# A change to a kernel

A Trainium2 kernel in Tile for eight cores. Each change is traced through the code before it is run; then its result is given, and at the end why.

## The inputs

From the reference program:

~~~python
D_MODEL = 1024
BATCH = 1
SEQ = 2048
DEPTH = 1
HEAD_DIM = 64
N_HEADS_A = 8
N_KV_A = 2
N_HEADS_B = 8
D_A = N_HEADS_A * HEAD_DIM
D_KV_A = N_KV_A * HEAD_DIM
D_B = N_HEADS_B * HEAD_DIM
D_MIX = D_A + D_B
D_IN = D_A + 2 * D_KV_A + 3 * D_B
D_FF = 4 * D_MODEL
D_PLE = 256
GRID_W = 64
ROPE_THETA = 10000.0
ROPE_HALF = HEAD_DIM // 2
Q_BLOCK = 128
DILATED_PATTERNS = ((128, 1), (512, 4), (2048, 16))
N_BUCKETS = 32
MAX_DISTANCE = 1024
EPS = 1e-6
NEG_BIG = -1e30
kernel_name = "hymba_axial_gqa_dilated_swa_encoder_layer"
_drawn_inputs = setup_float32
def setup_float32(seed: int = 0) -> dict:
    key = jax.random.key(0)
    ks = jax.random.split(key, 20)
    nrm = lambda k, shape, scale: jax.random.normal(k, shape, jnp.float32) * scale
    gain = lambda k, shape: 1.0 + 0.05 * jax.random.normal(k, shape, jnp.float32)
    return {
        "x": nrm(ks[0], (BATCH, SEQ, D_MODEL), 1.0),
        "p": nrm(ks[1], (DEPTH, BATCH, SEQ, D_PLE), 1.0),
        "w_in": nrm(ks[2], (DEPTH, D_MODEL, D_IN), D_MODEL ** -0.5),
        "g_attn_pre": gain(ks[3], (DEPTH, D_MODEL)),
        "g_q": gain(ks[4], (DEPTH, HEAD_DIM)),
        "g_k": gain(ks[5], (DEPTH, HEAD_DIM)),
        "g_out_a": gain(ks[6], (DEPTH, D_A)),
        "g_out_b": gain(ks[7], (DEPTH, D_B)),
        "w_out": nrm(ks[8], (DEPTH, D_MIX, D_MODEL), D_MIX ** -0.5),
        "g_attn_post": gain(ks[9], (DEPTH, D_MODEL)),
        "rel_bias": nrm(ks[10], (N_BUCKETS, N_HEADS_B), 0.5),
        "g_mlp_pre": gain(ks[11], (DEPTH, D_MODEL)),
        "w_ff1": nrm(ks[12], (DEPTH, D_MODEL, D_FF), D_MODEL ** -0.5),
        "w_ff2": nrm(ks[13], (DEPTH, D_FF, D_MODEL), D_FF ** -0.5),
        "g_mlp_post": gain(ks[14], (DEPTH, D_MODEL)),
        "g_ple": gain(ks[15], (DEPTH, D_MODEL)),
        "w_ple_gate": nrm(ks[16], (DEPTH, D_MODEL, D_MODEL), D_MODEL ** -0.5),
        "w_ple_proj": nrm(ks[17], (DEPTH, D_PLE, D_MODEL), D_PLE ** -0.5),
    }
def setup_float32(seed=0):
    import zlib
    import numpy as np
    out = dict(_drawn_inputs(seed))
    spreads = {}
    factors = {'g_ple': 23.875}
    for name, (base, spread) in spreads.items():
        noise = np.random.default_rng([zlib.crc32(name.encode()), seed]).standard_normal(out[name].shape)
        drawn = base * np.exp(spread * noise) if base else spread * noise
        out[name] = __import__('jax').numpy.asarray(drawn.astype(out[name].dtype))
    for name, factor in factors.items():
        out[name] = (out[name] * factor).astype(out[name].dtype)
    return out
def setup_inputs():
    return {k: jnp.asarray(v).astype(jnp.bfloat16) for k, v in setup_float32(0).items()}
~~~

## The kernel

This version passes the check below. Parts that the changes do not touch are left out, as marked.

~~~python
import contextlib
import math
import ml_dtypes
import numpy as np
import concourse.bass as bass
from concourse import mybir
from concourse.libnrt import PhysicalAddress
from concourse.replica_groups import get_dma_mask_from_physical, logical_to_physical_core_id
BF = mybir.dt.bfloat16
F32 = mybir.dt.float32
ACT = mybir.ActivationFunctionType
ALU = mybir.AluOpType
AX = mybir.AxisListType
GROUPS = [list(range(8))]
EPS = 1e-6
def input_shard_spec():
    own = ("core_a", "core_b", "hbm")
    return {"x": (None, own, None), "p": (None, None, own, None)}
def _bucket(rel):
    rel = np.asarray(rel)
    n = np.abs(rel)
    f = np.float32
    large = 8 + (
        np.log(np.maximum(n, 8).astype(f) / f(8)) / f(math.log(1024 / 8)) * f(8)
    ).astype(np.int32)
    large = np.minimum(large, 15)
    return np.where(rel > 0, 16, 0) + np.where(n < 8, n, large)
def _bias_select():
    sel = np.zeros((32, 1024), np.float32)
    def put(col, d, w):
        if w:
            sel[_bucket(d), col] = w
    for i in range(383):
        d = 191 - i
# ... lines 35 to 38 left out
    for i in range(255):
        d = 127 - i
        if 16 < abs(d) <= 64:
            put(768 + i, 16 * d, 1)
    return sel
def _all_distances():
    d = np.arange(4096) - 2047
    return (_bucket(d)[None, :] == np.arange(32)[:, None]).astype(np.float32)
def _multiplicity():
    d = np.arange(3968)[None, :] - 1920 - np.arange(128)[:, None]
    n = np.abs(d)
    return ((n <= 64) * 1.0 + (n <= 256) * (d % 4 == 0) + (n <= 1024) * (d % 16 == 0)).astype(np.float32)
def _rope():
    t = np.arange(2048)
    inv = (10000.0 ** (-np.arange(16, dtype=np.float32) / 16)).astype(np.float32)
    ang = np.concatenate(
        [(t // 64)[:, None] * inv, (t % 64)[:, None] * inv], axis=-1
    ).astype(np.float32)
    tab = 8 * np.concatenate([np.cos(ang), np.sin(ang)], -1)
    tab = tab.reshape(16, 128, 64).transpose(1, 0, 2).reshape(128, 1024)
    return np.ascontiguousarray(tab).astype(ml_dtypes.bfloat16)
def kernel(tc, ins, outs):
    nc = tc.nc
    out = outs[0]
    x = ins["x"]
    dve, act, gps, pe, sp = nc.vector, nc.scalar, nc.gpsimd, nc.tensor, nc.sync
    c_ident = nc.inline_tensor(np.eye(128).astype(ml_dtypes.bfloat16), name="c_ident")
    c_sel = nc.inline_tensor(_bias_select().astype(ml_dtypes.bfloat16), name="c_sel")
# ... lines 67 to 70 left out
    T2 = range(2)
    with contextlib.ExitStack() as es:
        es.enter_context(tc.manual_schedule())
        const = es.enter_context(tc.tile_pool(name="const", bufs=1))
        ps = es.enter_context(tc.psum_pool(name="ps", bufs=1))
        dram = es.enter_context(tc.tile_pool(name="dram", bufs=1, space=bass.MemoryType.DRAM))
        small = es.enter_context(tc.tile_pool(name="small", bufs=4))
        ffw = es.enter_context(tc.tile_pool(name="ffw", bufs=1))
        def bank(tag, shape, dtype=F32):
            return ps.tile(shape, dtype, tag=tag, name=tag, bufs=1)
        def unit(shape, dtype=F32):
            return ps.tile(shape, dtype, tag="u", name="u", bufs=2)
        def w16(name):
            return ffw.tile([128, 8, 1024], BF, tag="w16", name=name, bufs=5)
        es_att = contextlib.ExitStack()
        att = es_att.enter_context(tc.tile_pool(name="att", bufs=1, side="right"))
        es_proj = contextlib.ExitStack()
        early = es_proj.enter_context(tc.tile_pool(name="early", bufs=1))
        work = es_proj.enter_context(tc.tile_pool(name="work", bufs=2))
        w_in = ins["w_in"][0].rearrange("(k p) c -> p k c", p=128)
        xo = const.tile([128, 2, 1024], BF, name="xo")
        for t in T2:
            sp.dma_start(out=xo[:, t, :], in_=x[0, 128 * t : 128 * t + 128, :])
        w_kv = early.tile([128, 8, 256], BF, name="w_kv")
        sp.dma_start(out=w_kv[:], in_=w_in[:, :, 512:768])
        gcol = const.tile([128, 3, 8], BF, name="gcol")
        act.dma_start(out=gcol[:, 2], in_=ins["g_attn_pre"][0].rearrange("(k p) -> p k", p=128))
        ident = const.tile([128, 128], BF, name="ident")
        act.dma_start(out=ident[:], in_=c_ident[:, :])
        pid = sp.partition_id()
        gqk = early.tile([128, 2, 64], BF, name="gqk")
        act.dma_start(out=gqk[:, 0], in_=ins["g_q"][0].partition_broadcast(128))
        act.dma_start(out=gqk[:, 1], in_=ins["g_k"][0].partition_broadcast(128))
        rown = early.tile([128, 2, 64], BF, name="rown")
        sp.dma_start(out=rown[:].rearrange("p t c -> p (t c)"), in_=c_rope[:, bass.ds(pid * 128, 128)])
        w_sb = early.tile([128, 8, 256], BF, name="w_sb")
        cols = [pid * 64, pid * 64 + 1792, pid * 64 + 768, pid * 64 + 1280]
        for j in T2:
            sp.dma_start(out=w_sb[:, :, j * 64 : j * 64 + 64], in_=w_in[:, :, bass.ds(cols[j], 64)])
        rope = early.tile([128, 16, 64], BF, name="rope")
        idle = early.tile([128, 512], BF, name="idle")
        dve.memset(idle[:], 0.0)
        def warm(n, cols):
            o = bank("b", [128, 512])
            for _ in range(n):
                pe.matmul(o[:, 0:cols], lhsT=idle[:, 0:128], rhs=idle[:, 0:cols], start=True, stop=True)
        warm(10, 512)
        eps1 = const.tile([128, 2], F32, name="eps1")
        dve.memset(eps1[:, 0:1], EPS)
        dve.memset(eps1[:, 1:2], 64 * EPS)
        mhalf = const.tile([128, 1], F32, name="mhalf")
        dve.memset(mhalf[:], -0.5)
        def rsqrt(dst, src, bias):
            act.activation(out=dst, in_=src, func=ACT.Ln, bias=bias)
            act.activation(out=dst, in_=dst, func=ACT.Exp, scale=-0.5)
        kv_all = att.tile([128, 8, 260], BF, name="kv_all")
        kbz = att.tile([128, 2048], BF, name="kbz")
        qkb = att.tile([128, 2048], BF, name="qkb")
        vb = att.tile([128, 16, 66], BF, name="vb")
        dve.memset(kbz[64:128, :], 0.0)
        dve.memset(vb[:, :, 64:66], 1.0)
        gpre = const.tile([128, 8], F32, name="gpre")
        dve.tensor_copy(out=gpre[:], in_=gcol[:, 2])
        def rope_tables(eng, t1, t2, src, which, n):
            g = gqk[:, which : which + 1, :]
            for h in T2:
                eng.tensor_mul(
                    out=t1[:, :, 32 * h : 32 * h + 32], in0=src[:, :, 0:32],
                    in1=g[:, :, 32 * h : 32 * h + 32].to_broadcast([128, n, 32]),
                )
            eng.tensor_mul(
                out=t2[:, :, 0:32], in0=src[:, :, 32:64], in1=gneg[:, which : which + 1, :].to_broadcast([128, n, 32])
            )
            eng.tensor_mul(out=t2[:, :, 32:64], in0=src[:, :, 32:64], in1=g[:, :, 0:32].to_broadcast([128, n, 32]))
        def norm_rope(v, t1, t2, shape, tag):
            sq = work.tile([128, *shape, 64], BF, name="sq" + tag)
            dve.tensor_mul(out=sq[:], in0=v, in1=v)
            s2 = small.tile([128, *shape], F32, name="s2" + tag)
# ... lines 149 to 151 left out
            a = work.tile([128, *shape, 64], BF, name="ra" + tag)
            b = work.tile([128, *shape, 64], BF, name="rb" + tag)
            e = (slice(None),) * (1 + len(shape))
            lo, hi = (*e, slice(0, 32)), (*e, slice(32, 64))
            dve.tensor_mul(out=a[:], in0=v, in1=t1)
            dve.tensor_mul(out=b[lo], in0=v[hi], in1=t2[lo])
            dve.tensor_mul(out=b[hi], in0=v[lo], in1=t2[hi])
            dve.tensor_add(out=a[:], in0=a[:], in1=b[:])
            dve.tensor_mul(out=v, in0=a[:], in1=s2[:].unsqueeze(len(shape) + 1).to_broadcast([128, *shape, 64]))
        xT_own = [[early.tile([128, 4, 128], BF, name=f"xT_own{t}{e}") for e in T2] for t in T2]
        xT_all = [[early.tile([128, 8, 4, 128], BF, name=f"xT_all{t}{e}") for e in T2] for t in T2]
        kv_own = early.tile([128, 8, 260], BF, name="kv_own")
        v_own = kv_own[:, :, 128:260].rearrange("p s (t c) -> p s t c", t=2)
        dve.memset(v_own[:, :, :, 64:66], 1.0)
        qds = [early.tile([128, 4, 192], BF, name=f"qd{i}") for i in T2]
        for qd in qds:
            gps.memset(qd[:], 0.0)
        kv = bank("a", [128, 2, 256])
        cc = es_proj.enter_context(
            tc.collective(
# ... lines 172 to 174 left out
        def gather_x(t, e):
            dst = xT_all[t][e][:].rearrange("p r k c -> p r (k c)")
            sem = cc.sems[2 * t + e]
            inc = cc.remote_dma_broadcast_einops(
                dst, xT_own[t][e][:].rearrange("p k c -> p (k c)"), remote_sem=sem, repeat="R p f -> S p R f"
            )
            cc.wait_inc(sem, inc, acquire=[dst])
        xn, tps = [], []
        for t in T2:
            xn.append(work.tile([128, 1024], BF, name="xn"))
            ss = small.tile([128, 1], F32, name="ss")
            act.activation(out=xn[t][:], in_=xo[:, t, :], func=ACT.Square, scale=1 / 32, accum_out=ss[:])
            rsqrt(ss[:], ss[:], eps1[:, 0:1])
            dve.tensor_scalar_mul(xn[t][:], xo[:, t, :], ss[:])
            tps.append([unit([128, 4, 128], BF) if t else bank("cd"[e], [128, 4, 128], BF) for e in T2])
            for k in range(8):
                pe.transpose(tps[t][k // 4][:, k % 4, :], xn[t][:, k * 128 : k * 128 + 128], ident[:])
            warm(3, 512)
            dve.tensor_tensor(
                out=xT_own[t][0][:], in0=tps[t][0][:], in1=gpre[:, 0:4].unsqueeze(2).to_broadcast([128, 4, 128]),
                op=ALU.mult,
            )
# ... lines 197 to 201 left out
            else:
                dve.tensor_tensor(
                    out=xT_own[t][1][:], in0=tps[t][1][:],
                    in1=gpre[:, 4:8].unsqueeze(2).to_broadcast([128, 4, 128]), op=ALU.mult,
                )
                gather_x(0, 0)
                gather_x(0, 1)
        sc_a = const.tile([128, 1], F32, name="sc_a")
        gmax = small.tile([128, 2], F32, name="gmax")
        dve.tensor_reduce(out=gmax[:], in_=gqk[:], axis=AX.X, op=ALU.max, apply_absolute_value=True)
        dve.tensor_mul(out=sc_a[:], in0=gmax[:, 0:1], in1=gmax[:, 1:2])
        dve.tensor_scalar(out=sc_a[:], in0=sc_a[:], scalar1=70 / 8, scalar2=0.125, op0=ALU.is_le, op1=ALU.mult)
        gneg = early.tile([128, 2, 32], BF, name="gneg")
        dve.tensor_scalar_mul(gneg[:], gqk[:, :, 32:64], -1.0)
        tk = early.tile([128, 2, 2, 64], BF, name="tk")
        rope_tables(dve, tk[:, 0], tk[:, 1], rown[:], 1, 2)
        t1q = early.tile([128, 16, 64], BF, name="t1q")
        t2q = early.tile([128, 16, 64], BF, name="t2q")
# ... lines 220 to 224 left out
        passed = dram.tile([1, 2], BF, name="passed")
        sp.dma_start(out=passed[:], in_=xT_own[0][1][0:1, 0, 0:2])
        sp.dma_start(out=rope[:].rearrange("p t c -> p (t c)"), in_=c_rope[:, :])
        for j in (2, 3):
            sp.dma_start(out=w_sb[:, :, j * 64 : j * 64 + 64], in_=w_in[:, :, bass.ds(cols[j], 64)])
        rb = early.tile([32, 1], BF, name="rb")
        sp.dma_start(out=rb[:], in_=ins["rel_bias"][:, bass.ds(pid, 1)])
        sel = early.tile([32, 1024], BF, name="sel")
        sp.dma_start(out=sel[:], in_=c_sel[:, :])
        warm(8, 512)
        kvs = work.tile([128, 2, 2, 64], BF, name="kvs", bufs=1)
# ... lines 236 to 238 left out
        norm_rope(
            kvs[:], tk[:, 0].unsqueeze(1).to_broadcast([128, 2, 2, 64]),
            tk[:, 1].unsqueeze(1).to_broadcast([128, 2, 2, 64]), [2, 2], "k",
        )
        for h in T2:
            act.copy(
                out=v_own[:, 4 * h : 4 * h + 4, :, 0:64],
                in_=kv[:, :, 128 + 64 * h : 192 + 64 * h].unsqueeze(1).to_broadcast([128, 4, 2, 64]),
            )
        for hh in T2:
            tkk = bank("bc"[hh], [128, 128], BF)
            pe.transpose(tkk[:], kvs[:, hh].rearrange("p t c -> p (t c)"), ident[:])
            (act.copy if hh else dve.tensor_copy)(
                out=kv_own[:, 4 * hh : 4 * hh + 4, 0:128], in_=tkk[:].unsqueeze(1).to_broadcast([128, 4, 128])
            )
        inc = cc.remote_dma_broadcast_einops(
# ... lines 255 to 260 left out
        ys = [const.tile([128, 8, 128], BF, name=f"ys{t}") for t in T2]
        yr = [const.tile([128, 8, 128], BF, name=f"yr{t}") for t in T2]
        vdram = dram.tile([2048, 66], BF, name="vdram")
        vdv = vdram[:].rearrange("(r t p) c -> t p r c", t=2, p=128)
        def project(g, tags):
            t, r0 = g // 2, 4 * (g % 2)
            xt = xT_all[t]
            tiles = slice(2 * r0 + t, 2 * r0 + t + 7, 2)
            st = {}
            def natural(k):
                if k == 0:
                    st["pq"] = bank(tags[0], [128, 4, 128])
                for j in range(4):
                    pe.matmul(
                        st["pq"][:, j, :], lhsT=xt[k // 4][:, r0 + j, k % 4, :], rhs=w_sb[:, k, 0:128],
                        start=k == 0 and j == 0, stop=False, skip_group_check=True,
                    )
                if k == 7:
                    q = qds[g % 2][:, :, 64:128]
                    dve.tensor_copy(out=q, in_=st["pq"][:, :, 0:64])
                    act.copy(out=vb[:, tiles, 0:64], in_=st["pq"][:, :, 64:128])
                    sp.dma_start(out=vdv[t][:, r0 : r0 + 4, :], in_=vb[:, tiles, :])
                    norm_rope(q, t1q[:, tiles], t2q[:, tiles], [4], "q")
            def transposed_proj(k):
                if k == 0:
                    st["pb"] = bank("a", [128, 4, 128])
                pe.matmul(
                    st["pb"][:].rearrange("p r c -> p (r c)"), lhsT=w_sb[:, k, 128:256],
                    rhs=xt[k // 4][:, r0 : r0 + 4, k % 4, :], start=k == 0, stop=k == 7,
                )
                if k == 7:
                    cols = qkb[:].rearrange("p (r t c) -> t p r c", r=8, t=2)[t][:, r0 : r0 + 4, :]
                    dve.tensor_copy(out=cols, in_=st["pb"][:])
                    dve.tensor_mul(out=sqb[:, 4 * g : 4 * g + 4], in0=cols, in1=cols)
                    sp.dma_start(
                        out=kbz[0:64, :].rearrange("p (r t c) -> t p r c", r=8, t=2)[t][:, r0 : r0 + 4, :],
                        in_=cols[64:128],
                    )
            def queries():
                tq = bank(tags[1], [128, 2, 4, 128], BF)
                for z in T2:
                    for j in range(4):
                        pe.transpose(tq[:, z, j, :], qds[g % 2][:, j, 64 - 64 * z : 192 - 64 * z], ident[:])
                qas[g] = att.tile([128, 2, 4, 128], BF, name="qa", bufs=4)
                dve.tensor_copy(out=qas[g][:], in_=tq[:])
            return (
                [lambda k=k: natural(k) for k in range(8)], [lambda k=k: transposed_proj(k) for k in range(8)], [queries]
            )
        LAG = 2
        pipe = []
        def step(scores, weights, *fill):
            scores()
            pipe.append(weights)
            if len(pipe) > LAG:
                pipe.pop(0)()
            for f in fill:
                f()
        def drain(*fill):
            pipe.pop(0)()
            for f in fill:
                f()
        def mixer_a(g):
            t, r0 = g // 2, 4 * (g % 2)
            st = {}
            def scores(kp):
                s = unit([128, 2, 512])
                for e in T2:
                    pe.matmul(
                        s[:, e, :], lhsT=kv_all[:, kp, 0:128],
                        rhs=qas[g][:, e].rearrange("p a c -> p (a c)"), start=True, stop=True,
                    )
                st[kp] = att.tile([128, 2, 512], BF, name="pt", bufs=3)
                act.activation(out=st[kp][:], in_=s[:], func=ACT.Exp, scale=sc_a[:, 0:1])
            def weights(kp):
                if kp == 0:
                    st["o"] = bank("cd"[g % 2], [128, 4, 66])
                oa = st["o"]
                for e in T2:
                    j = 2 * kp + e
                    for i in range(4):
                        pe.matmul(
                            oa[:, i, 0:65], lhsT=st[kp][:, e, 128 * i : 128 * i + 128], rhs=kv_all[:, kp, 128 + 66 * e : 193 + 66 * e],
                            start=j == 0 and i == 0, stop=False, skip_group_check=True,
                        )
                if kp == 7:
                    rd = small.tile([128, 4], F32, name="rda")
                    dve.reciprocal(out=rd[:], in_=oa[:, :, 64])
                    y = ys[t][:, r0 : r0 + 4, 0:64]
                    if t:
                        dve.tensor_scalar_mul(rd[:], rd[:], safe[:, 0:1])
                    dve.tensor_mul(out=y, in0=oa[:, :, 0:64], in1=rd[:].unsqueeze(2).to_broadcast([128, 4, 64]))
                    if t:
                        dve.tensor_add(out=y, in0=y, in1=ya_safe[:, r0 : r0 + 4])
            return [((lambda k=k: scores(k)), (lambda k=k: weights(k))) for k in range(8)]
        half = early.tile([128, 2], BF, name="half")
        gps.memset(half[:], 0.0)
        gps.memset(half[0:64, 0:1], 1.0)
        gps.memset(half[64:128, 1:2], 1.0)
        sqb = w_kv[:].rearrange("p k (a c) -> p (k a) c", a=2)
        sc_b = const.tile([128, 1], F32, name="sc_b")
        safe = const.tile([128, 1], F32, name="safe")
        unsafe = const.tile([1, 1], mybir.dt.int32, name="unsafe")
        n2max = small.tile([128, 2], BF, name="n2max")
        lim = small.tile([128, 2], F32, name="lim")
        def norms_b():
            n2 = bank("b", [128, 16, 2])
            for j in range(16):
                pe.matmul(n2[:, j, :], lhsT=sqb[:, j, :], rhs=half[:], start=True, stop=True)
            dve.tensor_reduce(out=n2max[:], in_=n2[:].rearrange("p j s -> p s j"), axis=AX.X, op=ALU.max)
        def bound_b():
            m = bank("b", [128, 3, 128])
            for i in T2:
                pe.matmul(
                    m[:, i, :], lhsT=n2max[:, i : i + 1].to_broadcast([128, 128]), rhs=ident[:], start=True, stop=True
                )
            pe.matmul(
                m[:, 2, 0:32], lhsT=rb[:].to_broadcast([32, 128]), rhs=ident[0:32, 0:32], start=True, stop=True
            )
            bmax = small.tile([128, 1], F32, name="bmax")
            dve.tensor_reduce(out=lim[:], in_=m[:, 0:2, :], axis=AX.X, op=ALU.max)
            dve.tensor_reduce(
                out=bmax[:], in_=m[:, 2, 0:32], axis=AX.X, op=ALU.max, apply_absolute_value=True
            )
            dve.tensor_mul(out=sc_b[:], in0=lim[:, 0:1], in1=lim[:, 1:2])
            dve.tensor_scalar(
                out=sc_b[:], in0=sc_b[:], scalar1=float((8 * 50) ** 2), scalar2=0.125, op0=ALU.is_le, op1=ALU.mult
            )
            dve.scalar_tensor_tensor(sc_b[:], bmax[:], 20.0, sc_b[:], ALU.is_le, ALU.mult)
            dve.tensor_scalar(out=safe[:], in0=sc_a[:], scalar1=sc_b[:, 0:1], scalar2=64.0, op0=ALU.mult, op1=ALU.mult)
            dve.tensor_scalar(
                out=unsafe[:], in0=safe[0:1, :], scalar1=-1.0, scalar2=1.0, op0=ALU.mult, op1=ALU.add
            )
        qas = [None] * 4
        p0, p1, p2, p3 = project(0, "bc"), project(1, "dd"), project(2, "bd"), project(3, "bb")
        for f in p0[0] + p0[1] + p1[0] + p0[2]:
            f()
        eb = early.tile([32, 1], BF, name="eb")
        dve.tensor_scalar_min(eb[:], rb[:], 20.0)
        act.activation(out=eb[:], in_=eb[:], func=ACT.Exp)
        mrow = rope[:].rearrange("p a b -> p (a b)")
        mp = unit([128, 1024])
        for hh in T2:
            pe.matmul(
                mp[:, hh * 512 : hh * 512 + 512], lhsT=eb[:].to_broadcast([32, 128]), rhs=sel[:, hh * 512 : hh * 512 + 512],
                start=True, stop=True,
            )
        dve.tensor_copy(out=mrow, in_=mp[:])
        mdram = dram.tile([128, 1024], BF, name="mdram")
        bdram = dram.tile([128, 4096], BF, name="bdram")
        sp.dma_start(out=mdram[:], in_=mrow)
        m1 = att.tile([128, 4, 256], BF, name="m1")
        m2 = att.tile([128, 4, 256], BF, name="m2")
        m3 = att.tile([128, 128], BF, name="m3")
        md = mdram[:]
        sp.dma_start(out=m1[:], in_=bass.AP(md.tensor, md.offset + 127, [[1023, 128], [0, 4], [1, 256]]))
        sp.dma_start(out=m2[:], in_=bass.AP(md.tensor, md.offset + 384 + 127, [[1023, 128], [0, 4], [1, 256]]))
        sp.dma_start(out=m3[:], in_=bass.AP(md.tensor, md.offset + 768 + 127, [[1023, 128], [1, 128]]))
        w_out = w16("w_out")
        wo = ins["w_out"][0]
        sp.dma_start(out=w_out[0:64], in_=wo[0:512, :].rearrange("(h p) d -> p h d", p=64))
        sp.dma_start(out=w_out[64:128], in_=wo[512:1024, :].rearrange("(h p) d -> p h d", p=64))
        f1 = ins["w_ff1"][0].rearrange("(k p) f -> p k f", p=128)
        w_ff1 = []
        def load_ff1(c):
            w_ff1.append(w16("w_ff1"))
            for e in T2:
                sp.dma_start(
                    out=w_ff1[c][:, 4 * e : 4 * e + 4, :], in_=f1[:, 4 * e : 4 * e + 4, c * 1024 : c * 1024 + 1024]
                )
        fill = p1[1] + p1[2] + p2[0] + p2[1] + p2[2] + p3[0] + p3[1] + p3[2] + [norms_b, bound_b]
        a0, a1 = mixer_a(0), mixer_a(1)
        for n, u in enumerate(a0 + a1[:4]):
            step(*u, *fill[4 * n : 4 * n + 4])
        es_proj.close()
        es_b = contextlib.ExitStack()
        attb = es_b.enter_context(tc.tile_pool(name="attb", bufs=1, side="right"))
        v2 = attb.tile([128, 4, 4, 66], BF, name="v2")
        v3 = attb.tile([128, 16, 66], BF, name="v3")
        vv = vdram[:].rearrange("(j p r) c -> r p j c", p=128, r=4)
        for rr in range(4):
            sp.dma_start(out=v2[:, rr], in_=vv[rr])
        sp.dma_start(out=v3[:], in_=vdram[:].rearrange("(p r) c -> p r c", r=16))
        go = const.tile([128, 8], BF, name="go")
        sp.dma_start(out=go[0:64], in_=ins["g_out_a"][0].rearrange("(h p) -> p h", p=64))
        sp.dma_start(out=go[64:128], in_=ins["g_out_b"][0].rearrange("(h p) -> p h", p=64))
        sp.dma_start(out=gcol[:, 0], in_=ins["g_mlp_pre"][0].rearrange("(k p) -> p k", p=128))
        sp.dma_start(out=gcol[:, 1], in_=ins["g_ple"][0].rearrange("(k p) -> p k", p=128))
        grow = const.tile([128, 2, 1024], BF, name="grow")
        sp.dma_start(out=grow[:, 0], in_=ins["g_attn_post"][0].partition_broadcast(128))
        sp.dma_start(out=grow[:, 1], in_=ins["g_mlp_post"][0].partition_broadcast(128))
        for c in range(3):
            load_ff1(c)
        for u in a1[4:]:
            step(*u)
        ob = []
        started = [False] * 4
        def pv(v, pt, lo, n, step):
            if not ob:
                ob.extend(bank(t, [65, 512]) for t in "abcd")
            c0 = 0
            while c0 < n:
                t0 = lo + c0 * step
                b = t0 // 512
                m = min(n - c0, -(-((b + 1) * 512 - t0) // step))
                o = t0 - 512 * b
                pe.matmul(
                    ob[b][:, o : o + (m - 1) * step + 1 : step], lhsT=v, rhs=pt[:, c0 : c0 + m],
                    start=not started[b], stop=False, skip_group_check=True,
                )
                started[b] = True
                c0 += m
        def band(k_of, q_of, v_of, n_of, m, step_):
            lim = [n_of(j) for j in range(4)]
            st = {}
            def scores():
                s = unit([128, 4, 256])
                pt = st["pt"] = att.tile([128, 4, 256], BF, name="pt", bufs=3)
                for j, (a0, a1) in enumerate(lim):
                    q0 = q_of(j) + step_ * a0
                    pe.matmul(
                        s[:, j, a0:a1], lhsT=kbz[:, k_of(j) : k_of(j) + 127 * step_ + 1 : step_],
                        rhs=qkb[:, q0 : q0 + step_ * (a1 - a0 - 1) + 1 : step_], start=True, stop=True,
                    )
                f = slice(lim[0][0], 768 + lim[3][1])
                sf, pf, mf = (z[:].rearrange("p a b -> p (a b)") for z in (s, pt, m))
                act.activation(out=pf[:, f], in_=sf[:, f], func=ACT.Exp, scale=sc_b[:, 0:1])
                dve.tensor_mul(out=pf[:, f], in0=pf[:, f], in1=mf[:, f])
            def weights():
                for j, (a0, a1) in enumerate(lim):
                    pv(v_of(j), st["pt"][:, j, a0:a1], q_of(j) + step_ * a0, a1 - a0, step_)
            return scores, weights
        def comb(u):
            st = {}
            def scores():
                s = unit([128, 8, 128])
                pt = st["pt"] = att.tile([128, 8, 128], BF, name="pt", bufs=3)
                for jj in range(8):
                    rr = 8 * u + jj
                    pe.matmul(
                        s[:, jj, :], lhsT=kbz[:, rr : rr + 2033 : 16], rhs=qkb[:, rr : rr + 2033 : 16],
                        start=True, stop=True,
                    )
                act.activation(out=pt[:], in_=s[:], func=ACT.Exp, scale=sc_b[:, 0:1])
                dve.tensor_mul(out=pt[:], in0=pt[:], in1=m3[:].unsqueeze(1).to_broadcast([128, 8, 128]))
            def weights():
                for jj in range(8):
                    rr = 8 * u + jj
                    pv(v3[:, rr, 0:65], st["pt"][:, jj, :], rr, 128, 16)
            return scores, weights
        units_b = [
            band(
                lambda j, u=u: 512 * u + 128 * j, lambda j, u=u: 512 * u + 128 * j - 64,
                lambda j, u=u: vb[:, 4 * u + j, 0:65],
                lambda j, u=u: (64 if 4 * u + j == 0 else 0, 192 if 4 * u + j == 15 else 256), m1, 1,
            )
            for u in range(4)
        ]
        units_b += [
            band(
                lambda j, r=r: r + 512 * j, lambda j, r=r: r + 512 * j - 256, lambda j, r=r: v2[:, r, j, 0:65],
                lambda j: (64 if j == 0 else 0, 192 if j == 3 else 256), m2, 4,
            )
            for r in range(4)
# ... lines 524 to 527 left out
        obs = attb.tile([65, 2048], BF, name="obs")
        def finish_b1():
            for b in (2, 0, 1, 3):
                dve.tensor_copy(out=obs[:, 512 * b : 512 * b + 512], in_=ob[b][:])
        def finish_b2(hh):
            tb = bank("ab"[hh], [128, 4, 2, 66], BF)
            for i in range(8):
                c0 = 1024 * hh + 128 * i
                pe.transpose(tb[:, i // 2, i % 2, 0:65], obs[:, c0 : c0 + 128], ident[0:65, 0:65])
            rd = small.tile([128, 4, 2], F32, name="rd")
            dve.reciprocal(out=rd[:], in_=tb[:, :, :, 64])
            for t in T2:
                dve.tensor_mul(
                    out=ys[t][:, 4 * hh : 4 * hh + 4, 64:128], in0=tb[:, :, t, 0:64],
                    in1=rd[:, :, t : t + 1].to_broadcast([128, 4, 64]),
                )
        late = es.enter_context(tc.tile_pool(name="late", bufs=1, reuse_waits="tile"))
        work = es.enter_context(tc.tile_pool(name="work2", bufs=2, reuse_waits="tile"))
        def mean_sq(src, n, dst, on_dve=False):
            junk = work.tile([128, 1024], BF, name="junk", bufs=1)
            j = junk[:, 0 : int(np.prod(src.shape[1:]))]
            if len(src.shape) == 3:
                j = j.rearrange("p (a b) -> p a b", a=src.shape[1])
            if on_dve:
                dve.scalar_tensor_tensor(j, src, 1 / n, src, ALU.mult, ALU.mult, accum_out=dst)
            else:
                act.activation(out=j, in_=src, func=ACT.Square, scale=n**-0.5, accum_out=dst)
        def transposed(dst, src, tag, g, e):
            tp = bank(tag, [128, 4, 128], BF)
            for k in range(4):
                pe.transpose(tp[:, k, :], src[:, 512 * e + 128 * k : 512 * e + 128 * k + 128], ident[:])
            dve.tensor_tensor(
                out=dst[:], in0=tp[:], in1=g[:, 4 * e : 4 * e + 4].unsqueeze(2).to_broadcast([128, 4, 128]),
                op=ALU.mult,
            )
        def mm512(o, lhsT, w, ks, n, c):
            for k in ks:
                pe.matmul(
                    o, lhsT=lhsT(k), rhs=w(k)[:, 512 * c : 512 * c + 512], start=k == 0, stop=k == n - 1
                )
        def residual_stats(st, o, c, g):
            if c == 0:
                st["v"] = small.tile([128, 2], F32, name="v")
                st["og"] = work.tile([128, 1024], F32, name="og")
            mean_sq(o[:], 1024, st["v"][:, c : c + 1])
            dve.tensor_mul(
                out=st["og"][:, 512 * c : 512 * c + 512], in0=o[:], in1=grow[:, g, 512 * c : 512 * c + 512]
            )
        def residual_sum(st, g, bias, res, dst):
            v = st["v"]
            dve.scalar_tensor_tensor(v[:, 0:1], v[:, 0:1], bias, v[:, 1:2], ALU.add, ALU.add)
            gps.tensor_tensor(out=v[:, 0:1], in0=v[:, 0:1], in1=mhalf[:], op=ALU.pow)
            c0, c1 = slice(0, 512), slice(512, 1024)
            dve.scalar_tensor_tensor(dst[:, c0], st["og"][:, c0], v[:, 0:1], res[:, c0], ALU.mult, ALU.add)
            scaled = work.tile([128, 512], BF, name="scaled", bufs=1)
            act.activation(out=scaled[:], in_=st["og"][:, c1], func=ACT.Copy, scale=v[:, 0:1])
            dve.tensor_add(out=dst[:, c1], in0=scaled[:], in1=res[:, c1])
        h1 = [late.tile([128, 1024], BF, name=f"h1{t}") for t in T2]
        h2 = [late.tile([128, 1024], BF, name=f"h2{t}") for t in T2]
        x2 = [[late.tile([128, 4, 128], BF, name=f"x2{t}{e}") for e in T2] for t in T2]
        x3 = [[late.tile([128, 4, 128], BF, name=f"x3{t}{e}") for e in T2] for t in T2]
        fT = [late.tile([128, 32, 128], BF, name=f"fT{t}") for t in T2]
        e1 = [late.tile([128, 1], F32, name=f"e1{t}") for t in T2]
        ppj = late.tile([128, 2, 1024], BF, name="ppj")
        def post_attention(t, tags):
            st = {}
            def norms():
                v = small.tile([128, 2], F32, name="vy")
                for a in T2:
                    mean_sq(yr[t][:, :, 64 * a : 64 * a + 64], 512, v[:, a : a + 1], t == 0)
                dve.tensor_scalar_add(v[:], v[:], EPS)
                gps.tensor_tensor(out=v[:], in0=v[:], in1=mhalf[:].to_broadcast([128, 2]), op=ALU.pow)
                st["yn"] = work.tile([128, 8, 128], BF, name="yn")
                for a in T2:
                    dve.tensor_scalar_mul(
                        st["yn"][:, :, 64 * a : 64 * a + 64], yr[t][:, :, 64 * a : 64 * a + 64], v[:, a : a + 1]
                    )
            def turn(e):
                st[f"yT{e}"] = work.tile([128, 4, 128], BF, name="yT", bufs=4)
                transposed(st[f"yT{e}"], st["yn"][:].rearrange("p a b -> p (a b)"), tags[e], go, e)
            def out_proj(c, ks):
                if ks[0] == 0:
                    st[c] = bank(tags[1 - c], [128, 512])
                mm512(st[c][:], lambda k: st[f"yT{k // 4}"][:, k % 4, :], lambda k: w_out[:, k, :], ks, 8, c)
                if ks[-1] == 7:
                    residual_stats(st, st[c], c, 0)
            def add():
                residual_sum(st, 0, EPS, xo[:, t, :], h1[t])
            def turn2():
                for e in T2:
                    transposed(x2[t][e], h1[t], tags[e], gcol[:, 0], e)
            def eps2():
                mean_sq(h1[t][:], 1024, e1[t][:], True)
                dve.tensor_scalar_add(e1[t][:], e1[t][:], EPS)
                dve.tensor_mul(out=e1[t][:], in0=e1[t][:], in1=e1[t][:])
                dve.tensor_scalar_mul(e1[t][:], e1[t][:], EPS)
            return norms, turn, out_proj, add, turn2, eps2
        def ff1(t, tags):
            def piece(f):
                pf = bank(tags[(f // 4) % len(tags)], [128, 4, 128])
                for e in range(4):
                    c0 = 128 * ((f + e) % 8)
                    for k in range(8):
                        pe.matmul(
                            pf[:, e, :], lhsT=w_ff1[f // 8][:, k, c0 : c0 + 128], rhs=x2[t][k // 4][:, k % 4, :],
                            start=k == 0, stop=k == 7,
                        )
                rl = work.tile([128, 4, 128], BF, name="rl")
                act.activation(out=rl[:], in_=pf[:], func=ACT.Relu)
                dve.tensor_mul(out=fT[t][:, f : f + 4, :], in0=rl[:], in1=rl[:])
            return [lambda f=f: piece(f) for f in range(0, 32, 4)]
        poT = const.tile([128, 2, 2, 128], BF, name="poT")
        def p_turn():
            tpp = bank("c", [128, 2, 2, 128], BF)
            for t in T2:
                for k in T2:
                    pe.transpose(tpp[:, t, k, :], po[:, t, 128 * k : 128 * k + 128], ident[:])
            dve.tensor_copy(out=poT[:], in_=tpp[:])
        def p_projection(t):
            pq = unit([128, 2, 512])
            for c in T2:
                mm512(pq[:, c], lambda k: poT[:, t, k, :], lambda k: w_ple[:, k, :], T2, 2, c)
            act.activation(out=ppj[:, t, :], in_=pq[:].rearrange("p a b -> p (a b)"), func=ACT.Copy, scale=0.5)
        def ff2(o, t, c, ks):
            for k in ks:
                pe.matmul(
                    o[:], lhsT=fT[t][:, k, :], rhs=w_ff2[k // 8][:, k % 8, 512 * c : 512 * c + 512],
                    start=k == 0, stop=k == 31,
                )
        es_cc = contextlib.ExitStack()
        cc = es_cc.enter_context(tc.collective(replica_groups=GROUPS, shared_outs=[y[:] for y in yr], sems=2))
        passed2 = dram.tile([1, 2], BF, name="passed2")
        w_ple = late.tile([128, 2, 1024], BF, name="w_ple")
        po = const.tile([128, 2, 256], BF, name="po")
        def swap(t):
            inc = cc.remote_dma_broadcast_einops(
                yr[t][:], ys[t][:], remote_sem=cc.sems[t], rearrange="R p S f -> S p R f"
            )
            cc.wait_inc(cc.sems[t], inc, acquire=[yr[t][:]])
            if t == 0:
                sp.dma_start(out=passed2[:], in_=yr[0][0:1, 0, 0:2])
                sp.dma_start(out=w_ple[:], in_=ins["w_ple_proj"][0].rearrange("(k p) d -> p k d", p=128))
                sp.dma_start(out=po[:], in_=ins["p"][0, 0].rearrange("(t p) d -> p t d", p=128))
                load_ff1(3)
        ya_safe = const.tile([128, 8, 64], BF, name="ya_safe")
        dve.memset(ya_safe[:], 0.0)
        unsafe_r = []
        def read_flag():
            unsafe_r.append(nc.values_load(unsafe[0:1, 0:1], min_val=0, max_val=1))
        def by_true_max():
# ... lines 678 to 680 left out
            far = x3[0][0][:].rearrange("p a b -> p (a b)")[:, 0:496]
            sp.dma_start(out=rb_f, in_=ins["rel_bias"][:, bass.ds(pid, 1)])
            sp.dma_start(out=sel_f, in_=c_self[:, :])
            for c in range(8):
                cs = slice(512 * c, 512 * c + 512)
                o = bank("ab"[c % 2], [128, 512])
                pe.matmul(o[:], lhsT=rb_f.to_broadcast([32, 128]), rhs=sel_f[:, cs], start=True, stop=True)
                dve.tensor_copy(out=bvec[:, cs], in_=o[:])
            sp.dma_start(out=bdram[:], in_=bvec)
            bd = bdram[:]
            sp.dma_start(out=bias[:, 0:3968], in_=bass.AP(bd.tensor, bd.offset + 127, [[4095, 128], [1, 3968]]))
            sp.dma_start(out=mult, in_=c_mult[:, :])
            for c in range(8):
                cs = slice(496 * c, 496 * c + 496)
                dve.tensor_scalar(
                    out=far, in0=mult[:, cs], scalar1=0.0, scalar2=-1e30, op0=ALU.is_equal, op1=ALU.mult
                )
                dve.tensor_add(out=bias[:, cs], in0=bias[:, cs], in1=far)
            for g in range(4):
                for z, dst in enumerate((h2[g // 2], ppj[:, g // 2])):
                    dve.tensor_copy(out=dst[:, 512 * (g % 2) : 512 * (g % 2) + 512], in_=qas[g][:, z])
            def rows(q, keys, v, off, dst):
                m, rd = small.tile([128, 2], F32, name="ms"), small.tile([128, 1], F32, name="rs")
                s = []
                for h in T2:
                    s.append(unit([128, 1024]))
                    for c in T2:
                        pe.matmul(
                            s[h][:, 512 * c : 512 * c + 512], lhsT=q(h), rhs=keys(h, c), start=True, stop=True
                        )
                    if off is not None:
                        dve.scalar_tensor_tensor(
                            s[h][:], s[h][:], 0.125, bias[:, bass.ds(off + 1024 * h, 1024)], ALU.mult, ALU.add
                        )
                    dve.tensor_reduce(out=m[:, h : h + 1], in_=s[h][:], axis=AX.X, op=ALU.max)
                scale = 0.125 if off is None else 1.0
                dve.tensor_max(out=m[:, 0:1], in0=m[:, 0:1], in1=m[:, 1:2])
                dve.tensor_scalar_mul(m[:, 0:1], m[:, 0:1], -scale)
                o = bank("b", [128, 66])
                for h in T2:
                    p = h1[h][:]
                    act.activation(out=p, in_=s[h][:], func=ACT.Exp, scale=scale, bias=m[:, 0:1])
                    if off is not None:
                        dve.tensor_mul(out=p, in0=p, in1=mult[:, bass.ds(off + 1024 * h, 1024)])
                    tp = bank("a", [128, 8, 128], BF)
                    for j in range(8):
                        pe.transpose(tp[:, j, :], p[:, 128 * j : 128 * j + 128], ident[:])
# ... lines 728 to 734 left out
                dve.reciprocal(out=rd[:], in_=o[:, 64:65])
                dve.tensor_scalar_mul(dst, o[:, 0:64], rd[:, 0:1])
            with tc.For_i(0, 8, 1) as r:
                one = bass.ds(r, 1)
                for t in T2:
                    rows(
                        lambda h: qkb[:, bass.ds(r * 256 + 128 * t, 128)],
                        lambda h, c: kbz[:, 1024 * h + 512 * c : 1024 * h + 512 * c + 512],
                        lambda h, j: vb[:, 8 * h + j, 0:65], 1920 - 128 * t - r * 256,
                        ys[t][:, one, 64:128].rearrange("p a c -> p (a c)"),
                    )
                    rows(
                        lambda h: (ppj[:, t] if h else h2[t])[:, bass.ds(r * 128, 128)],
                        lambda h, c: kv_all[:, 4 * c : 4 * c + 4, 0:128],
                        lambda h, j: kv_all[:, j, 128 + 66 * h : 193 + 66 * h], None,
                        (ya_safe[:, one] if t else ys[t][:, one, 0:64]).rearrange("p a c -> p (a c)"),
                    )
        def guard():
            with tc.If(unsafe_r[0] != 0):
                by_true_max()
        post0, post1 = post_attention(0, "ab"), post_attention(1, "cd")
        fills = {
            0: [read_flag], 1: [finish_b1],
            4: [lambda: finish_b2(0), lambda: finish_b2(1), guard, lambda: swap(0)],
            7: [post0[0]], 11: [lambda: post0[1](0), lambda: post0[1](1)],
            12: [lambda: post0[2](0, range(4))], 13: [lambda: post0[2](0, range(4, 8)), p_turn],
            14: [lambda: post0[2](1, range(4))], 15: [lambda: post0[2](1, range(4, 8))],
        }
        for n, u in enumerate(mixer_a(2) + mixer_a(3)):
# ... lines 764 to 768 left out
        p_projection(1)
        spin = bank("d", [128, 512])
        for _ in range(6):
            pe.matmul(spin[:], lhsT=ident[:], rhs=w_ple[:, 0, 0:512], start=True, stop=True)
        post0[3]()
        post0[4]()
# ... lines 775 to 777 left out
        arrived = dram.tile([1, 2], BF, name="arrived")
        sp.dma_start(out=arrived[:], in_=yr[1][0:1, 0, 0:2])
        late2 = es.enter_context(tc.tile_pool(name="late2", bufs=1, side="right", reuse_waits="tile"))
        f2 = ins["w_ff2"][0].rearrange("(k p) d -> p k d", p=128)
        w_ff2 = []
        for c in range(4):
            w_ff2.append(late2.tile([128, 8, 1024], BF, name=f"w_ff2{c}") if c < 2 else w16("w_ff2"))
# ... lines 785 to 789 left out
        sp.dma_start(out=w_gate[:], in_=ins["w_ple_gate"][0].rearrange("(k p) d -> p k d", p=128))
# ... lines 791 to 814 left out
        gple = const.tile([128, 8], F32, name="gple")
        dve.tensor_copy(out=gple[:], in_=gcol[:, 1])
        fin = h1
        rows = out[0].rearrange("(r t p) d -> t p r d", r=8, t=2)
        def send(t, cs, sem):
            inc = cc.remote_dma_broadcast_einops(
                every[t][:, :, cs], fin[t][:, cs], remote_sem=sem, repeat="R p f -> S p R f"
            )
            cc.wait_inc(sem, inc, acquire=[every[t][:, :, cs]])
        def tail(t):
            st = {}
            def turn(e, first=None):
                tp = unit([128, 4, 128], BF)
                for k in range(4):
                    pe.transpose(tp[:, k, :], h2[t][:, 512 * e + 128 * k : 512 * e + 128 * k + 128], ident[:])
                if first is not None:
                    first()
                dve.tensor_copy(out=x3[t][e][:], in_=tp[:])
            def squares():
                st["v"] = small.tile([128, 2], F32, name="v3")
                for e in T2:
                    mean_sq(h2[t][:, 512 * e : 512 * e + 512], 256, st["v"][:, e : e + 1])
            def scale():
                v = st["v"]
                dve.scalar_tensor_tensor(v[:, 0:1], v[:, 0:1], 4 * EPS, v[:, 1:2], ALU.add, ALU.add)
                gps.tensor_tensor(out=v[:, 0:1], in0=v[:, 0:1], in1=mhalf[:], op=ALU.pow)
                dve.tensor_add(out=h2[t][:], in0=h2[t][:], in1=ppj[:, t, :])
            def gate(c0, w, tag):
                cs = slice(c0, c0 + w)
                o = bank(tag, [128, w])
                for k in range(8):
                    pe.matmul(
                        o[:], lhsT=x3[t][k // 4][:, k % 4, :], rhs=w_gate[:, k, cs], start=k == 0, stop=k == 7
                    )
                th = work.tile([128, w], BF, name="th")
                act.activation(out=th[:], in_=o[:], func=ACT.Tanh, scale=st["v"][:, 0:1])
                def finish():
                    gp = work.tile([128, w], BF, name="gp")
                    dve.tensor_mul(out=gp[:], in0=th[:], in1=ppj[:, t, cs])
                    dve.tensor_add(out=fin[t][:, cs], in0=gp[:], in1=h2[t][:, cs])
                return finish
            return turn, squares, scale, gate
# ... lines 857 to 859 left out
        for c in T2:
            o = bank("ab"[c], [128, 512])
            ff2(o, 0, c, range(32))
            residual_stats(st0, o, c, 1)
        residual_sum(st0, 1, e1[0][:], h1[0], h2[0])
        turn, squares, scale, gate = tail(0)
        o = bank("c", [128, 512])
        ff2(o, 1, 0, range(0, 14))
        turn(0)
# ... lines 869 to 872 left out
        gate(0, 512, "a")()
        send(0, slice(0, 512), cc.sems[0])
        sp.dma_start(out=rows[0][:, :, 0:512], in_=every[0][:, :, 0:512])
        ff2(o, 1, 0, range(22, 32))
        residual_stats(st1, o, 0, 1)
        gate(512, 256, "b")()
        send(0, slice(512, 768), cc.sems[1])
        sp.dma_start(out=rows[0][:, :, 512:768], in_=every[0][:, :, 512:768])
        o = bank("d", [128, 512])
        ff2(o, 1, 1, range(32))
        residual_stats(st1, o, 1, 1)
        residual_sum(st1, 1, e1[1][:], h1[1], h2[1])
        last = gate(768, 256, "a")
        spin = unit([128, 512])
        for _ in range(5):
            pe.matmul(spin[:], lhsT=ident[:], rhs=ppj[:, 0, 0:512], start=True, stop=True)
        def to_first(pieces):
            for arm in tc.SwitchCoreId([mybir.EngineType.Pool]):
# ... lines 891 to 894 left out
                for t, c0, w, sem in pieces:
                    cs = slice(c0, c0 + w)
                    if rank:
                        cc.remote_dma(
                            every[t][:, rank, cs], fin[t][:, cs], remote_sem=cc.sems[sem], pid=to.pnc,
                            routing_id=to.rid, dma_engine_mask=masks[rank],
                        )
                    else:
                        cc.wait_inc(
                            cc.sems[sem], sum(m.bit_count() for m in masks[1:]), acquire=[every[t][:, 1:8, cs]]
                        )
        turn, squares, scale, gate = tail(1)
# ... lines 907 to 914 left out
        with tc.If(pid == 0):
            for t, c0 in [(0, 768), (1, 0), (1, 256), (1, 512), (1, 768)]:
                cs = slice(c0, c0 + 256)
                sp.dma_start(out=rows[t][:, 0, cs], in_=fin[t][:, cs])
                sp.dma_start(out=rows[t][:, 1:8, cs], in_=every[t][:, 1:8, cs])
~~~

## The check

Each version is built for the chip and then run in the instruction-level simulator with its race detector on. The run must end, and the outputs must be finite and agree with the reference within bounds. A version can fail by a data race, a semaphore race, a deadlock, NaN or inf, wrong values, a read of memory that it has not written, or a refusal by the build. The simulator fills memory that was never written with NaN and refuses most reads of bytes that still belong to an earlier tile. Tile gives a tile its slot at its first write; tiles of one tag take their slots in the order in which the code first writes them, while other ready work may be reordered; a deadlock over slots is found when the kernel is built. The race detector takes semaphore waits and drains, with what follows from them, as order. Queue order serves between TensorE's matmuls and transposes, except in the row-tile case below; on another engine it does not order a compute instruction's write after an earlier compute instruction's read, whatever the distance. It also counts as data races, when nothing orders them, two engines on one PSUM bank and 32-partition quadrant, reads included; two matmuls from different row tiles of one tiling mode into one bank and quadrant; and two Pool instructions in which different Q7 cores both read or both write the same 16 partitions, the cores being counted from each operand's start partition. A wait on an engine's compute instruction covers its earlier compute instructions. Most reads of SBUF or PSUM bytes last written under another tensor's name are refused, padding included.

## Change 1, to the kernel above

~~~diff
--- before.py
+++ after.py
@@ -391,30 +391,29 @@
                 out=unsafe[:], in0=safe[0:1, :], scalar1=-1.0, scalar2=1.0, op0=ALU.mult, op1=ALU.add
             )
         qas = [None] * 4
-        p0, p1, p2, p3 = project(0, "bc"), project(1, "dd"), project(2, "bd"), project(3, "bb")
-        for f in p0[0] + p0[1] + p1[0] + p0[2]:
-            f()
+        p0, p1, p2, p3 = project(0, "bc"), project(1, "dd"), project(2, "bb"), project(3, "bb")
         eb = early.tile([32, 1], BF, name="eb")
         dve.tensor_scalar_min(eb[:], rb[:], 20.0)
         act.activation(out=eb[:], in_=eb[:], func=ACT.Exp)
         mrow = rope[:].rearrange("p a b -> p (a b)")
-        mp = unit([128, 1024])
-        for hh in T2:
-            pe.matmul(
-                mp[:, hh * 512 : hh * 512 + 512], lhsT=eb[:].to_broadcast([32, 128]), rhs=sel[:, hh * 512 : hh * 512 + 512],
-                start=True, stop=True,
-            )
-        dve.tensor_copy(out=mrow, in_=mp[:])
         mdram = dram.tile([128, 1024], BF, name="mdram")
         bdram = dram.tile([128, 4096], BF, name="bdram")
-        sp.dma_start(out=mdram[:], in_=mrow)
         m1 = att.tile([128, 4, 256], BF, name="m1")
         m2 = att.tile([128, 4, 256], BF, name="m2")
         m3 = att.tile([128, 128], BF, name="m3")
-        md = mdram[:]
-        sp.dma_start(out=m1[:], in_=bass.AP(md.tensor, md.offset + 127, [[1023, 128], [0, 4], [1, 256]]))
-        sp.dma_start(out=m2[:], in_=bass.AP(md.tensor, md.offset + 384 + 127, [[1023, 128], [0, 4], [1, 256]]))
-        sp.dma_start(out=m3[:], in_=bass.AP(md.tensor, md.offset + 768 + 127, [[1023, 128], [1, 128]]))
+        def factors(hh):
+            cs = slice(512 * hh, 512 * hh + 512)
+            mp = bank("d", [128, 512])
+            pe.matmul(mp[:], lhsT=eb[:].to_broadcast([32, 128]), rhs=sel[:, cs], start=True, stop=True)
+            dve.tensor_copy(out=mrow[:, cs], in_=mp[:])
+            if hh:
+                sp.dma_start(out=mdram[:], in_=mrow)
+                md = mdram[:]
+                for o, dst in ((0, m1), (384, m2)):
+                    sp.dma_start(out=dst[:], in_=bass.AP(md.tensor, md.offset + o + 127, [[1023, 128], [0, 4], [1, 256]]))
+                sp.dma_start(out=m3[:], in_=bass.AP(md.tensor, md.offset + 768 + 127, [[1023, 128], [1, 128]]))
+        for f in p0[0] + p0[1] + p1[0][:6] + p0[2] + p1[0][6:]:
+            f()
         w_out = w16("w_out")
         wo = ins["w_out"][0]
         sp.dma_start(out=w_out[0:64], in_=wo[0:512, :].rearrange("(h p) d -> p h d", p=64))
@@ -427,7 +426,8 @@
                 sp.dma_start(
                     out=w_ff1[c][:, 4 * e : 4 * e + 4, :], in_=f1[:, 4 * e : 4 * e + 4, c * 1024 : c * 1024 + 1024]
                 )
-        fill = p1[1] + p1[2] + p2[0] + p2[1] + p2[2] + p3[0] + p3[1] + p3[2] + [norms_b, bound_b]
+        fill = p1[1] + p1[2] + [lambda: factors(0), lambda: factors(1)] + p2[1] + p2[0]
+        fill += p3[1] + p3[0] + p2[2] + [norms_b, bound_b] + p3[2]
         a0, a1 = mixer_a(0), mixer_a(1)
         for n, u in enumerate(a0 + a1[:4]):
             step(*u, *fill[4 * n : 4 * n + 4])
~~~

### Trace

1. The diff, hunk by hunk.
 - `p2` tags change from "bd" to "bb": its `tq` moves from PSUM bank d to bank b.
 - The direct loop over `p0[0] + p0[1] + p1[0] + p0[2]` moves below; `eb` (early pool, [32,1]) is now formed before it.
 - `mp` goes from a two-bank `unit` tile to two uses of `bank("d", [128, 512])` inside `factors(hh)`. The writes to `mrow`, the store to `mdram` and the loads of `m1`, `m2`, `m3` go into that closure.
 - The loop returns as `p0[0] + p0[1] + p1[0][:6] + p0[2] + p1[0][6:]`.
 - `fill` is reordered and gains two `factors` calls.

2. Count of the fills. Indices: `p1[1]` 0-7, `p1[2]` 8, `factors` 9 and 10, `p2[1]` 11-18, `p2[0]` 19-26, `p3[1]` 27-34, `p3[0]` 35-42, `p2[2]` 43, `norms_b` 44, `bound_b` 45, `p3[2]` 46. That is 47. The loop `for n, u in enumerate(a0 + a1[:4])` has 12 steps of four, so 48 places. Nothing is dropped; the last slice 44:48 holds three.

3. Are the queries ready for each mixer? `mixer_a(0)` reads `qas[0]`, set by `p0[2]` before the loop. `mixer_a(1)` scores start at n=8; `p1[2]` at index 8 runs at n=2. `qas[2]` comes at n=10 and `qas[3]` at n=11, while `mixer_a(2) + mixer_a(3)` is stepped only after the bands. The list is indexed inside `scores`, at call time, so no `None` is taken.

4. Do the `qds` halves get overwritten too soon? `qds[g % 2]`: g=0 and 2 share `qds[0]`, g=1 and 3 share `qds[1]`. Writes and reads of `qds[0]`: `p0[0]` k=7, `p0[2]`, then `p2[0]` at 26, `p2[2]` at 43. Of `qds[1]`: `p1[0]` k=7, `p1[2]` at 8, `p3[0]` at 42, `p3[2]` at 46. Delaying `p2[2]` past `p3[0]` crosses only the other buffer. The zero halves stay untouched, since `q` is columns 64:128.

5. The split of `p1[0]`. `p1[0][:6]` opens `pq` in bank d with `start` at k=0, j=0. Then `p0[2]` transposes into `bank(tags[1])`, bank c, eight [128,128] BF blocks, 2048 bytes, exactly one bank. The Trainium skill's PSUM page says a 2-byte transpose clears the written bits of its bank; that is bank c, so the open sums in d keep theirs. k=6 and 7 then continue with `start=False` and add. `p0[1]` was in bank a and has closed with `stop` at k=7.
 The PE now waits for `norm_rope` of group 0 between k=5 and k=6. That work needs `pq` of p0 in bank b, already complete, and no later matmul, so no cycle.

6. Bank d over time. `pq` of p1, read at k=7 by `dve.tensor_copy` and `act.copy`, before the 12 steps; `tq` of p1 at index 8, read into `qas[1]`; `mp` hh=0 at index 9, read by `tensor_copy`; `mp` hh=1 at index 10; these last three at n=2. With LAG=2, step n runs the weights of unit n-2, so the first use of `st["o"]` for `mixer_a(1)`, bank d, is at n=10. Is any d tile still live when the next is first written? Each one's last reader is issued before the next first write, in code order. Tile makes the release wait. Mixer 0 holds bank c from n=2, and `p0`'s `tq` there was consumed before the loop.

7. Bank b over time. `pq` of p2 19-26, `pq` of p3 35-42, `tq` of p2 at 43, `n2` at 44, `m` at 45, `tq` of p3 at 46. Could `tq` of p2 have its first write while `pq` of p3 is open? `pq` of p3 finishes at k=7, index 42, and both its evacuations are issued in that same call. `n2`'s reduce is issued in `norms_b`, `m`'s reduces in `bound_b`. One at a time; "bb" fits. Bank a takes `pb` at 0-7, 11-18, 27-34, each copied out at its own k=7 before the next k=0.

8. Do the norms see complete inputs? `sqb` rows `4 * g : 4 * g + 4` for g=3 are written at index 34; `norms_b` reads all 16 at 44. `n2max` is written there and read by `bound_b` at 45. Outside `bound_b`, `sc_b` is first used by bands, `unsafe` by `read_flag` and `safe` by `mixer_a(2)`, afterwards.

9. `factors` in detail. hh=0: `cs` 0:512, `mp` [128,512] F32 = 2048 bytes, one bank; lhsT [32,128] broadcast, rhs `sel[:, 0:512]`, both on partitions 0-31. hh=1: 512:1024. The K=32 matmuls use a single row position, start 0, and the waits of step 6 separate them from their predecessors. DVE copies PSUM to bf16 SBUF, which is legal. The store of `mrow` to `mdram` is under `if hh`, after both halves are written. Loads use offsets 0+127, 384+127 and 768+127, the same as the removed ones. The loop variable `o` is used at once, so no late binding.

10. `mrow` is a view of `rope`. The query tables `t1q`, `t2q` read `rope`; the exact lines are left out, but `norm_rope` in `p0[0]` already consumes the tables, so those reads precede `factors` in code. Tile's write-after-read dependency orders the copy, and the name is the same tile, so the foreign-name rule is not touched.

11. Lifetimes. `eb`, `sel` and `rope` are in `early`, closed by `es_proj.close()` after the 12 steps; `factors` ran at n=2. `m1`, `m2`, `m3` are in `att`, and are first read by bands after the loop. Pool sizes are unchanged; `unit` has one user fewer.

12. Could the moved `eb` block ACT for ever? Its Exp waits for the DVE min, which waits for the `rb` DMA on SP. The SP DMAs ahead need `xT_own[0][1]` and free tiles, nothing from p0's fills. `factors`' DMAs at n=2 wait for DVE, which waits for PE; mixer 0 needs `kv_all`, `qas[0]` and `sc_a`, so none needs an SP transfer queued behind them. `w_out`, now issued earlier, takes its `w16` slot freely. No cycle.

13. Values through DRAM and kbz: `vdv` stores of all groups end at index 42, and `v2`, `v3` load after the loop; `kbz` copies end at 34, before the bands.

14. Weighing: no fault found. The riskiest new access is the reuse of bank d by `factors` between p1's `tq` and mixer 1's sums. It is closed by `dve.tensor_copy(out=mrow[:, cs], in_=mp[:])` at n=2 against a first write at n=10. The forecast is a pass, with residual doubt in the left-out lines.

Verdict before the run: it passes the check (chance of passing: 90 in 100).

### Result

The version passed the check.

## Why change 1 passed

A near version deadlocked:

~~~text
concourse.bass_interp.DeadlockException: Deadlock detected!
Tile d_749 (needed by I-750, InstMatmult from kernel.py::303) is waiting for a slot of tag 'd' (without tag= or offset=, a tile's tag is its name) of pool 'ps' (bufs=1); all of that tag's slots are held by d_712.
If the tiles on a line above must be live at the same time, raise bufs= for their tag or give some of them another tag.
Core 0, ins I-751, InstMatmult from kernel.py::303 deadlocked waiting for instruction I-750, InstMatmult from kernel.py::303 to start in instruction I-751
[cut]
~~~

From that version to this one:

~~~diff
--- before.py
+++ after.py
@@ -392,5 +392,5 @@
             )
         qas = [None] * 4
-        p0, p1, p2, p3 = project(0, "bc"), project(1, "dd"), project(2, "bd"), project(3, "bb")
+        p0, p1, p2, p3 = project(0, "bc"), project(1, "dd"), project(2, "bb"), project(3, "bb")
         eb = early.tile([32, 1], BF, name="eb")
         dve.tensor_scalar_min(eb[:], rb[:], 20.0)
~~~

The tightest place is bank d, because `bank` gives each of its tags `bufs=1` and the new `fill` puts `p2[2]` at index 43.

At n=10, `step` runs the weights of unit 8 before its fills. These are `mixer_a(1)` with kp=0, and `st["o"] = bank("cd"[g % 2], [128, 4, 66])` opens bank d. The last reader of that tile is in the `kp == 7` branch, reached only in a later step. The slice 40:44 then calls `p2[2]`, whose `queries()` asks for `bank(tags[1], ...)`.

With `project(2, "bb")` that is bank b. The last tile there is p3's `pq`, whose evacuations were issued at index 42, so the slot comes free.

The near version kept "bd". Its message says d_749, needed by a matmult, waits for the only slot of tag 'd', held by d_712. Counted from the marked gaps, line 303 is the `pe.transpose` in `queries()`, so d_749 is p2's `tq`; the tile opened in bank d just before it is mixer 1's accumulator, d_712. The transposes stand in TensorE's stream ahead of the matmuls that would finish that accumulator.

In the kernel before the change `p2[2]` was index 25, at n=6, four steps before bank d was opened. The rule, one slot per tag, comes from the code's `bufs=1`, and that a live tile still holds it comes from the message.

On a chip. No chip run of this version is shown, and a pass in the simulator leaves that open.

The trace in hindsight. The forecast was right. Step 7 decided it: p2's `tq` is in bank b and follows the evacuations of p3's `pq`. Step 6 had the other half, mixer 1 opening bank d at n=10, but no step set that against p2's `tq` at index 43, also n=10, so the reason for the tag change went unstated. Step 14 ranked `factors` as the riskiest access, although it finishes at n=2, eight steps before that opening.

Step 10 leaned on left-out lines for the readers of `rope`, and step 3 likewise for the bands being stepped first. The pass settles both doubts as far as the simulator checks them.

To carry over. When fill work is reordered among steps that open a long-lived PSUM accumulator, list for each single-slot tag the step that opens it and the step of its last reader, and check that no moved piece asks for that tag in between.
